# A change to a kernel

A Trainium2 kernel in Tile. Each change is traced through the code before it is run; then its result is given, and at the end why.

## The inputs

From the reference program:

~~~python
D_MODEL = 1024
BATCH = 1
SEQ = 128
DEPTH = 4
DEC_BATCH = 1
DEC_SEQ = 1024
PAST_LEN = 128
GRID_W = 64
N_MIXERS = 3
N_CONV_LAYERS = (DEPTH + 2) // 3
N_NA_LAYERS = (DEPTH + 1) // 3
N_SSD_LAYERS = DEPTH // 3
RMS_EPS = 1e-6
LN_EPS = 1e-5
CONF_WIDTH = D_MODEL
CONF_K = 31
NA_HEADS = 16
NA_HEAD_DIM = D_MODEL // NA_HEADS
NA_WIDTH = NA_HEADS * NA_HEAD_DIM
NA_KH_MAX = 8
NA_KW = 16
NA_QB = 16
NA_KB = NA_QB + NA_KW
ATTN_BLOCK = 128
NEG_INF = -1e30
SSD_INNER = 2 * D_MODEL
SSD_HEAD_DIM = 64
SSD_HEADS = SSD_INNER // SSD_HEAD_DIM
SSD_STATE = 128
SSD_GROUPS = 4
SSD_GN = SSD_GROUPS * SSD_STATE
SSD_CONV = 7
SSD_CHUNK = 128
kernel_name = "hybrid_diffusion_trunk_step"
F32 = jnp.float32
~~~

The reference program's inputs, by name, type and shape:

~~~text
x_prompt: float32 [1, 128, 1024]
x_sample: float32 [1, 1024, 1024]
cache_k: float32 [1, 1, 128, 16, 64]
cache_v: float32 [1, 1, 128, 16, 64]
state_ssm: float32 [1, 1, 2, 32, 64, 128]
c: float32 [1, 1024]
c_ctx: float32 [1024]
ada_w: float32 [4, 1024, 3072]
ada_b: float32 [4, 3072]
norm_w: float32 [4, 1024]
final_norm_w: float32 [1024]
conv_w_in: float32 [2, 1024, 3072]
conv_b_in: float32 [2, 3072]
conv_w_dw: float32 [2, 31, 1024]
conv_b_dw: float32 [2, 1024]
conv_ln_w: float32 [2, 1024]
conv_ln_b: float32 [2, 1024]
conv_w_out: float32 [2, 1024, 1024]
conv_b_out: float32 [2, 1024]
na_w_in: float32 [1, 1024, 4096]
na_rpb: float32 [1, 16, 15, 31]
na_w_out: float32 [1, 1024, 1024]
ssd_w_in: float32 [1, 1024, 5184]
ssd_w_conv: float32 [1, 7, 3072]
ssd_b_conv: float32 [1, 3072]
ssd_a_log: float32 [1, 2, 32]
ssd_dt_bias: float32 [1, 2, 32]
ssd_d: float32 [1, 32]
ssd_norm_w: float32 [1, 2048]
ssd_w_out: float32 [1, 2048, 1024]
~~~

## The kernel

This version passes the check below. Parts that the changes do not touch are left out, as marked.

~~~python
from contextlib import ExitStack
from itertools import chain
import concourse.bass as bass
import concourse.tile as tile
from concourse import mybir
from concourse.masks import make_identity
from concourse._compat import with_exitstack
F32 = mybir.dt.float32
F32R = mybir.dt.float32r
I32 = mybir.dt.int32
U8 = mybir.dt.uint8
AF = mybir.ActivationFunctionType
ALU = mybir.AluOpType
AX = mybir.AxisListType
PSUM = bass.MemoryType.PSUM
DRAM = bass.MemoryType.DRAM
P = 128
D = 1024
KT = D // P
CTX = 128
LAT = 1024
T = CTX + LAT
BW = 384
NB = T // BW
DEPTH = 4
CONV_K = 31
CPAD = CONV_K // 2
ULEN = CPAD + CTX + CPAD + LAT + CPAD
CLEN = CTX + CPAD + LAT
RMS_EPS = 1e-6
LN_EPS = 1e-5
NEG = -1e30
POOL_TAPS = 10, 10
POOL_LAST = 10, 10
STEPS_A_UNIT = 4
GENS_A_UNIT = 3
TAIL0 = ([(), (), (0,), (1,), (2,), (3,), (4,), (5, 6)], (7,), 0, 10)
TAIL3 = ([(), (), (0,), (1,), (2,), (3,), (4,), (5, 6)], (7,), 1, 10)
NCH = T // P
SH = 32
NG = 4
SCONV = 7
SPAD = SCONV // 2
SULEN = SPAD + CTX + SPAD + LAT + SPAD
SCLEN = CTX + SPAD + LAT
Z_FILL = 6
ITS_A_UNIT = 0.75
ITS_MAX = 2
W_OUT = 0, 0, 1
GATE_A_UNIT = 4
OUT_SCAN = 4
GATE_DVE = 4
YO = 3
XSD = 1
Z_UNITS = [(m, 0) for m in range(2 * KT)]
Z_UNITS += [(m, b) for m in range(2 * KT) for b in (1, 2) if b == 1 or m < 2 * KT - Z_FILL]
Z_UNITS += [(m, 2) for m in range(2 * KT - Z_FILL, 2 * KT)]
LAG = 4
# ... lines 59 to 63 left out
VEC_AT = 5
SSD_ADA = [[(2 * m, 2 * m + 1) for m in range(KT)], [(16 + m,) for m in range(KT)], [()] * KT]
XBC_ORDER = list(range(16, 20)) + list(range(16)) + list(range(20, 24))
TAIL = {0: TAIL0, 3: TAIL3}
REST = 4
VECS = [("c", KT), ("c_ctx", KT), ("ada_b", 24 * DEPTH), ("norm_w", KT * DEPTH), ("conv_b_in", 48), ("conv_b_dw", 16),
# ... lines 70 to 72 left out
VAR_MM = 2
NA_FIRST = (0, 1), (2,), (3,)
NA_NEXT = (3,), (2,), (0, 1)
NA_LAST = (2,), (), (0, 1)
STEPS_P = 15
STEPS_L = 11
def segs(b):
    return [(0, CTX, 1), (CTX, BW, 0)] if b == 0 else [(0, BW, 0)]
# ... lines 81 to 93 left out
def tok(b, s0):
    return b * BW + s0
GR, GG, GC = 16, 8, 8
GROUPS = [(0, 2), (2, 5), (5, 8)]
ROWS = [(0, 4), (4, 10), (10, 16)]
def cols_of_rows(a, b):
    return a.rearrange("p (r j c) -> p j r c", r=GR, j=GG)[:, GROUPS[b][0]:GROUPS[b][1]]
def rows_of_cols(a, b):
    return a.rearrange("p (j r c) -> p r j c", r=GR, j=GG)[:, ROWS[b][0]:ROWS[b][1]]
def like(order, a, b):
    if order is cols_of_rows:
        return a.rearrange("p (j r c) -> p j r c", r=GR, c=GC)
    return a.rearrange("p (r j c) -> p r j c", j=GG, c=GC)
def interleave(a, na, b, nb):
    done = [False, False]
    i = k = 0
    while not all(done):
        if not done[0] and (done[1] or i * nb <= k * na):
            done[0] = next(a, StopIteration) is StopIteration
            i += 1
        else:
            done[1] = next(b, StopIteration) is StopIteration
            k += 1
def part(gen, n):
    for _ in range(n):
        if next(gen, StopIteration) is StopIteration:
            return
        yield
def run(steps):
    for s in steps:
        s()
        yield
def also(a, b, n=1):
    for _ in a:
        for _ in part(b, n):
            pass
        yield
class Kern:
    def __init__(self, ctx, tc, A, O, depth):
        self.tc, self.nc, self.A, self.O = tc, tc.nc, A, O
        nc = self.nc
        self.const = ctx.enter_context(tc.tile_pool(name="const", bufs=1))
        self.blkp = ctx.enter_context(tc.tile_pool(name="blk", bufs=9))
        self.wraw = ctx.enter_context(tc.tile_pool(name="wraw", bufs=3))
        self.wsp = ctx.enter_context(tc.tile_pool(name="wsp", bufs=2))
        self.work = ctx.enter_context(tc.tile_pool(name="work", bufs=2))
        self.dram = ctx.enter_context(tc.tile_pool(name="dram", bufs=1, space=DRAM))
        self.mmp = ctx.enter_context(tc.tile_pool(name="mm", bufs=3, space=PSUM))
        self.xs = [A["x"]] + [self.dram.tile([P, KT, T], F32, name=f"xs{i}") for i in range(1, DEPTH)]
# ... lines 143 to 149 left out
    def blk(self, name, dt=F32):
        return self.blkp.tile([P, KT, BW], dt, name=name, tag="blk")
    def wk(self, tag, width=BW):
        return self.work.tile([P, 512], F32, name=tag, tag=tag, bufs=2)[:, :width]
    def mm(self, name="mm"):
        return self.mmp.tile([P, 512], F32, name=name, tag="mm")
    def setup(self):
        nc, A, const = self.nc, self.A, self.const
        self.ident = const.tile([P, P], F32, name="ident")
        make_identity(nc, self.ident)
        self.ones = const.tile([P, P], F32, name="ones")
# ... lines 161 to 165 left out
        self.vec = const.tile([P, off], F32, name="vec")
        self.load(self.vec[:, :VEC0], A["vec"][:, :VEC0])
        self.load(self.x_blk(0), self.x_in(0))
        self.sc = const.tile([P, KT, 32], F32, name="sc")
# ... lines 170 to 173 left out
        self.sel = const.tile([P, 2], F32, name="sel")
        nc.vector.tensor_reduce(
            out=self.sel, in_=self.ident.rearrange("p (g c) -> p c g", c=32)[:, 0:2, :], axis=AX.X, op=ALU.add)
        self.mod = [const.tile([P, 3 * KT, 2], F32, name=f"mod{l}") for l in range(DEPTH)]
        self.amul = [const.tile([P, KT, 2], F32, name=f"amul{l}") for l in range(DEPTH)]
    def load(self, out, in_):
        self.tc.keep_in_program_order(self.nc.sync.dma_start(out=out, in_=in_))
    def v(self, nm, i):
        o = self.voff[nm] + i
        return self.vec[:, o:o + 1]
    def ada_tile(self, l, i):
# ... lines 185 to 192 left out
        sb = self.work.tile([P, P], F32, name="ada_sb", tag="ada_sb", bufs=2)
        nc.scalar.copy(out=sb, in_=ps[:, :P])
        def end():
            self.ada_end = lambda: None
            ps2 = self.mm("ada_ps2")
            nc.tensor.matmul(ps2[:, 0:2], lhsT=sb, rhs=self.sel, start=True, stop=True)
            nc.vector.tensor_scalar(out=self.mod[l][:, i, :], in0=ps2[:, 0:2], scalar1=self.v("ada_b", l * 24 + i),
                                    scalar2=None, op0=ALU.add)
            if KT <= i < 2 * KT:
                nc.vector.tensor_scalar(out=self.amul[l][:, i - KT, :], in0=self.mod[l][:, i, :], scalar1=1.0,
                                        scalar2=self.v("norm_w", l * KT + i - KT), op0=ALU.add, op1=ALU.mult)
        self.ada_end = end
        self.defer(1, lambda: self.ada_end())
    def ada_gen(self, l, i0=0, i1=24):
        if l < self.depth:
            for i in range(i0, i1):
                self.ada_tile(l, i)
                yield
    def ada(self, l, i0, i1):
        for _ in self.ada_gen(l, i0, i1):
            pass
    def x_in(self, b):
        return self.xs[0][:, :, b * BW:(b + 1) * BW]
    def x_blk(self, b):
        self.xb.append(self.blk(f"x{b}"))
        return self.xb[b]
    def x_sums(self, b):
        self.acc.append(self.accp(b))
        for k in range(KT):
            self.sumsq(self.acc[b], self.xb[b][:, k, :], k)
    def accp(self, b):
        return self.work.tile([P, BW], F32, name=f"ssq{b}", tag="ssq", bufs=3)
    def sumsq(self, acc, x, k):
        nc = self.nc
        if k == 0:
            nc.scalar.activation(out=acc, in_=x, func=AF.Square)
        else:
            sq = self.wk("sq")
            nc.scalar.activation(out=sq, in_=x, func=AF.Square)
            nc.gpsimd.tensor_tensor(out=acc, in0=acc, in1=sq, op=ALU.add)
    def rstd(self, acc, n, eps, times=1.0):
        nc = self.nc
        ps = self.mm("st_ps")
        for j in range(3):
            nc.tensor.matmul(ps[:, j:j + 1], lhsT=acc[:, j * P:(j + 1) * P], rhs=self.ones[:, 0:1], start=True,
                             stop=True)
        return (yield from self.spread(self.rsqrt(ps[:, 0:3], n, eps), times))
    def rstd_row(self, row, n, eps):
        nc = self.nc
        ps = self.mm("st_ps")
        s = self.work.tile([P, BW], F32, name="row", tag="dg", bufs=1)
        nc.scalar.copy(out=s[0:1, :], in_=row[0:1, :])
        for j in range(3):
            nc.tensor.matmul(ps[:, j:j + 1], lhsT=s[0:1, j * P:(j + 1) * P], rhs=self.ones[0:1, 0:1], start=True,
                             stop=True)
        return (yield from self.spread(self.rsqrt(ps[:, 0:3], n, eps)))
    def rsqrt(self, x, n, eps):
        v = self.nc.vector
        t = lambda name: self.work.tile([P, 3], F32, name=name, tag=name, bufs=2)
# ... lines 252 to 262 left out
    def spread(self, y, times=1.0):
# ... lines 264 to 266 left out
        dg = self.work.tile([P, BW], F32, name="dg", tag="dg", bufs=1)
# ... lines 268 to 272 left out
        r = self.work.tile([P, BW], F32, name="rstd", tag="rstd", bufs=2)
# ... lines 274 to 332 left out
    def wload(self, i, pool=None):
        if i < len(self.specs) and i not in self.raws:
            src, width = self.specs[i]
            if pool:
                raw = pool.tile([P, KT, P], F32, name="raw0", tag="raw0", bufs=RAW0)
            else:
                raw = self.wraw.tile([P, KT, P], F32, name="raw", tag="raw")
            width = width or P
            d = self.nc.sync.dma_start(out=raw[:, :, :width], in_=src[:, :, :width])
            if i < 2 * KT + 2:
                self.tc.keep_in_program_order(d)
            self.raws[i] = raw
    def wsplit(self, i):
        if i < len(self.specs) and i not in self.split:
            nc = self.nc
            self.wload(i)
            width, raw = self.specs[i][1], self.raws.pop(i)
            wh = self.wsp.tile([P, KT, P], F32R, name="wh", tag="wh")
            wl = self.wsp.tile([P, KT, P], F32R, name="wl", tag="wl")
            s = raw[:, :, :width]
            nc.scalar.copy(out=wh[:, :, :width], in_=s)
            self.w_eng.tensor_tensor(out=wl[:, :, :width], in0=s, in1=wh[:, :, :width].bitcast(F32),
                                     op=ALU.subtract)
            self.split[i] = wh, wl
    def ahead(self, i):
        for k in (1, 2):
            if i + k not in self.split:
                self.wload(i + k)
        for k in (1, 2):
            if i + k < len(self.specs) and self.specs[i + k][1]:
                self.wsplit(i + k)
                break
    def wtake(self):
        i = self.wi
        self.wi += 1
        assert self.specs[i][1]
        self.wsplit(i)
        self.ahead(i)
        return self.split.pop(i)
    def rtake(self):
        i = self.wi
        self.wi += 1
        assert not self.specs[i][1]
        self.wload(i)
        raw = self.raws.pop(i)
        if i >= 2 * KT:
            self.ahead(i)
        return raw
    def unit(self, out, w, h, width=P, first=True, last=True):
        nc = self.nc
        (wh, wl), (hh, hl) = w, h
        for k in range(KT):
            f, l = first and k == 0, last and k == KT - 1
            nc.tensor.matmul(out, lhsT=wh[:, k, :width], rhs=hh[:, k, :], start=f, stop=False)
            nc.tensor.matmul(out, lhsT=wh[:, k, :width], rhs=hl[:, k, :], start=False, stop=False)
            nc.tensor.matmul(out, lhsT=wl[:, k, :width], rhs=hh[:, k, :], start=False, stop=l)
        self.tick()
    def defer(self, n, fn):
        self.pend.append([n, fn])
# ... lines 392 to 410 left out
    def flush(self):
        while self.trickle:
            self.trickle.pop(0)()
        while self.steps:
            self.steps.pop(0)()
        while self.pend or self.gens:
            due, self.pend = self.pend, []
            for e in due:
                e[1]()
            while self.gens:
                self.advance()
    def advance(self):
        if self.gens and next(self.gens[0], StopIteration) is StopIteration:
            self.gens.pop(0)
    def hb(self, h, b):
        while h[b] is None and self.gens:
            self.advance()
        while h[b] is None:
            self.pend.pop(0)[1]()
            while h[b] is None and self.gens:
                self.advance()
        return h[b]
    def out_begin(self, l, bias=None, pool=None):
# ... lines 434 to 437 left out
        if bias is not None:
            self.gb = self.work.tile([P, KT, 2], F32, name="gb", tag="gb", bufs=1)
# ... lines 440 to 443 left out
        if self.fin:
            self.fwp = pool
            self.fw = pool.tile([P, D], F32, name="fw", bufs=1)
            nc.scalar.dma_start(out=self.fw, in_=self.A["final_norm_w"].unsqueeze(0).broadcast_to([P, D]))
    def out_unit(self, l, m, b, w, g, xm, x0, order=None, stream=False):
# ... lines 449 to 465 left out
        xo = self.fwp.tile([P, BW], F32, name="fx", tag="fx", bufs=3) if self.fin else xm if stream else self.xb[b][:, m, :]
# ... lines 467 to 477 left out
    def out_proj(self, l, g, bias=None, order=None):
        nc = self.nc
        with self.tc.tile_pool(name="xm", bufs=2, reuse_waits="tile") as pool:
            self.out_begin(l, bias, pool)
            for grp in ((0, 1), (2,)):
                x0, x1 = (grp[0] * BW, (grp[-1] + 1) * BW) if order is None else (0, T)
                for ms in [(0, 1)] + [(m,) for m in range(2, KT)]:
                    w, xm = {}, {}
                    for m in ms:
                        w[m] = self.wtake()
                        xm[m] = pool.tile([P, x1 - x0], F32, name="xm", tag="xm", bufs=2)
# ... lines 489 to 496 left out
    def next_norm(self, l, b, x=None):
        h, x, a = self.h, x or self.xb[b], self.acc[b]
        if self.fin:
            self.defer(2, lambda: self.final_end(b, x, a))
        else:
            self.defer(1, lambda: self.gens.append(self.norm(l + 1, b, x, a, h)))
    def conv_layer(self, l, j, order):
        nc, tc, h = self.nc, self.tc, self.h
        with tc.tile_pool(name="cp", bufs=1, space=PSUM, reuse_waits="tile") as cp, ExitStack() as stack:
            cw = stack.enter_context(tc.tile_pool(name="cw", bufs=2, reuse_waits="tile"))
            close = stack.close
            up = [cw.tile([P, ULEN], F32, name=f"u{i}", bufs=1) for i in range(3)]
# ... lines 509 to 511 left out
            zd = self.dram.tile([P, KT, T], F32, name=f"zd{l}")
            def g_unit(m, b, w, sg):
                ps = self.mm("g_ps")
                self.unit(ps[:, :BW], w, self.hb(h, b))
                nc.scalar.activation(out=sg[:, b * BW:(b + 1) * BW], in_=ps[:, :BW], func=AF.Sigmoid,
                                     bias=self.v("conv_b_in", j * 24 + KT + m))
            def v_unit(m, b, w, sg, u):
                ps = self.mm("v_ps")
                self.unit(ps[:, :BW], w, self.hb(h, b))
                for s0, s1, c in segs(b):
                    o = tok(b, s0) + (CPAD if c else 2 * CPAD)
                    nc.vector.scalar_tensor_tensor(
                        out=u[:, o:o + s1 - s0], in0=ps[:, s0:s1], scalar=self.v("conv_b_in", j * 24 + m),
                        in1=sg[:, tok(b, s0):tok(b, s1)], op0=ALU.add, op1=ALU.mult)
            def z_tile(m):
                w = self.wtake()
                zt = cw.tile([P, T], F32, name="zt", tag="sg", bufs=2)
# ... lines 529 to 540 left out
            def sums(k, blocks):
                for b in blocks:
                    nc.tensor.matmul(s1[b][:, :BW], lhsT=self.ones, rhs=cb[b][:, k, :], start=(k == 0),
                                     stop=(k == KT - 1))
            tiles = conv_order(l)
            for t in tiles:
                m = t[-1]
                if t[0] == "g":
                    sg = cw.tile([P, T], F32, name="sg", tag="sg", bufs=2)
# ... lines 550 to 555 left out
                elif t[0] == "v":
# ... lines 557 to 565 left out
                    if m == 0:
                        cb += [self.blk(f"c{b}") for b in range(NB)]
                        s1 += [cp.tile([P, 512], F32, name="s1", tag="s1", bufs=2) for _ in range(2)]
# ... lines 569 to 591 left out
            with tc.tile_pool(name="lz", bufs=3, reuse_waits="tile") as self.lz:
# ... lines 593 to 596 left out
    def conv_norm(self, cp, b, j, c, s1, sums, zd, g):
        nc = self.nc
        if b == VAR_MM:
            self.var = cp.tile([P, 3 * 512], F32, name="var", tag="ca", bufs=1)
        if b < 2:
            sums(KT - 1, (b,))
        else:
            s1.append(cp.tile([P, 512], F32, name="s1", tag="s1", bufs=2))
            for k in range(KT):
                sums(k, (b,))
        mu = self.work.tile([P, BW], F32, name="mu", tag="rstd", bufs=2)
# ... lines 608 to 618 left out
        for k in range(KT):
            z = self.lz.tile([P, BW], F32, name="zk", tag="zk", bufs=3)
# ... lines 621 to 630 left out
    def dwconv(self, cw, cp, u, cb, j, m, order, split=False):
        nc = self.nc
        wt = lambda t: self.v("conv_w_dw", (j * CONV_K + t) * KT + m)
        ca = cp.tile([P, 3 * 512], F32, name="ca", tag="ca", bufs=1)[:, :CLEN]
        pa = cw.tile([P, CLEN], F32, name="pa", tag="pa", bufs=1)
        np_ = (POOL_LAST if m == KT - 1 else POOL_TAPS)[j]
        nd = CONV_K - np_
        def views(b):
            if b is None:
                return [lambda a: a]
            if order is None:
                return [lambda a: a[:, tok(b, 0) + (CPAD if b else 0):tok(b, BW) + CPAD]]
            lat = lambda a: a[:, CTX + CPAD:].rearrange("p (r x) -> p r x", r=GR)[
                :, :, GROUPS[b][0] * GC:GROUPS[b][1] * GC]
            return ([] if b else [lambda a: a[:, :CTX]]) + [lat]
        def pool(f, t):
            u_t, p = f(u[:, t:t + CLEN]), f(pa)
            if t == nd:
                nc.scalar.activation(out=p, in_=u_t, func=AF.Identity, scale=wt(t),
                                     bias=self.v("conv_b_dw", j * KT + m))
                return
            pt = f(cw.tile([P, CLEN], F32, name="pt", tag="pt", bufs=2))
            nc.scalar.activation(out=pt, in_=u_t, func=AF.Copy, scale=wt(t))
            nc.gpsimd.tensor_tensor(out=p, in0=p, in1=pt, op=ALU.add)
        def dve(f, t):
            u_t, c = f(u[:, t:t + CLEN]), f(ca)
            if t == 0:
                nc.vector.tensor_scalar(out=c, in0=u_t, scalar1=wt(t), scalar2=None, op0=ALU.mult)
            else:
                nc.vector.scalar_tensor_tensor(out=c, in0=u_t, scalar=wt(t), in1=c, op0=ALU.mult, op1=ALU.add)
        def end(b):
            for s0, s1, w in segs(b):
                i = slice(tok(b, s0) + (0 if w else CPAD), tok(b, s1) + (0 if w else CPAD))
                o, a0, a1 = cb[b][:, m, s0:s1], ca[:, i], pa[:, i]
                if order is not None and not w:
                    o = like(order, o, b)
                    a0, a1 = (order(a[:, CTX + CPAD:], b) for a in (ca, pa))
                nc.vector.tensor_tensor(out=o, in0=a0, in1=a1, op=ALU.add)
        def steps(b):
            out = []
            for i in range(nd):
                out += [lambda f=f, t=i: dve(f, t) for f in views(b)]
                for q in range(i * np_ // nd, (i + 1) * np_ // nd):
                    out += [lambda f=f, t=nd + q: pool(f, t) for f in views(b)]
            return out + [lambda c=c: end(c) for c in (range(NB) if b is None else (b,))]
        return [steps(b) for b in (range(NB) if split else (None,))]
    def na_layer(self, l, j):
        nc, tc, h = self.nc, self.tc, self.h
        with tc.tile_pool(name="nw", bufs=2, reuse_waits="tile") as nw, \
                tc.tile_pool(name="np", bufs=2, space=PSUM, reuse_waits="tile") as npp:
# ... lines 681 to 684 left out
            ck = self.wraw.tile([P, KT, P], F32, name="ck", tag="raw")
# ... lines 686 to 692 left out
            self.ks = nw.tile([P, 2, T], F32R, name="ks", tag="ks", bufs=1)
            self.qd = nw.tile([P, 2, T], F32R, name="qd", tag="qd", bufs=1)
            self.ql = nw.tile([P, T], F32R, name="ql", tag="ql", bufs=1)
            od = self.dram.tile([P, KT, T], F32, name=f"od{l}")
            g, og = [None] * NB, [None] * NB
            prev = None
            for p in range(KT):
                st = {}
                proj = self.na_proj(nw, p, l, j, st, prev)
                if prev is None:
# ... lines 703 to 705 left out
                    self.zero = self.bt[:, 2560:2560 + P]
                    nc.gpsimd.memset(self.zero, 0.0)
                    for n in range(3):
                        self.load_bias(0, n)
# ... lines 710 to 718 left out
    def na_tail(self, od, og, g):
        for b in range(NB):
            og[b] = self.blk(f"og{b}")
            g[b] = self.blk(f"gh{b}", F32R), self.blk(f"gl{b}", F32R)
            self.na_split(od, og, g, b, 0, KT - 1)
            yield
    def na_split(self, od, og, g, b, k0, k1):
        nc = self.nc
        nc.sync.dma_start(out=og[b][:, k0:k1, :], in_=od[:, k0:k1, b * BW:(b + 1) * BW])
        for k in range(k0, k1):
            self.split_to(g[b], k, og[b][:, k, :])
    def split_to(self, g, k, x):
        nc, (gh, gl) = self.nc, g
        nc.scalar.copy(out=gh[:, k, :], in_=x)
        (nc.vector if k == KT - 1 else nc.gpsimd).tensor_tensor(out=gl[:, k, :], in0=x, in1=gh[:, k, :].bitcast(F32),
                                                                op=ALU.subtract)
    def stack_keys(self, ps, ks, lo):
        nc = self.nc
        for hd, hs in enumerate((slice(0, 64), slice(64, 128))):
            nc.scalar.copy(out=ks[hs, hd], in_=ps[hs])
            nc.vector.tensor_tensor(out=lo[hs], in0=ps[hs], in1=ks[hs, hd].bitcast(F32), op=ALU.subtract)
        nc.sync.dma_start(out=ks[64:128, 0].bitcast(F32), in_=lo[0:64].bitcast(F32))
        nc.sync.dma_start(out=ks[0:64, 1].bitcast(F32), in_=lo[64:128].bitcast(F32))
    def stack_queries(self, ps, qd, ql):
        nc = self.nc
        for hd, hs in enumerate((slice(0, 64), slice(64, 128))):
            nc.scalar.mul(qd[hs, hd], ps[hs], 0.125)
            nc.vector.scalar_tensor_tensor(out=ql[hs], in0=ps[hs], scalar=0.125, in1=qd[hs, hd].bitcast(F32),
                                           op0=ALU.mult, op1=ALU.subtract)
        nc.sync.dma_start(out=qd[64:128, 0].bitcast(F32), in_=qd[0:64, 0].bitcast(F32))
        nc.sync.dma_start(out=qd[0:64, 1].bitcast(F32), in_=qd[64:128, 1].bitcast(F32))
    def load_bias(self, p, part):
        s0, s1 = ((0, 512), (512, 896), (896, 1280))[part]
        self.nc.sync.dma_start(out=self.bt[:, :2560].rearrange("p (h n) -> p h n", h=2)[:, :, s0:s1],
                               in_=self.A["na_bias"][0, p][:, :, s0:s1])
    def na_proj(self, nw, p, l, j, st, last):
        nc, h = self.nc, self.h
        zt = nw.tile([P, T], F32, name="zt", tag="zt", bufs=2)
        vk = nw.tile([P, T // P, P], F32, name="vk", tag="vk", bufs=2)
# ... lines 758 to 761 left out
        def unit(i, b, w):
# ... lines 763 to 773 left out
            elif i == 3:
                for s0, s1, c in segs(b):
# ... lines 776 to 778 left out
                    th = th2[b % 2][:, s0:s1]
                    nc.scalar.activation(out=th, in_=ps[:, s0:s1], func=AF.Tanh, scale=0.5)
                    nc.scalar.activation(out=th, in_=th, func=AF.Copy, scale=0.5, bias=0.5)
                    th = th if c else like(cols_of_rows, th, b)
                    nc.vector.tensor_tensor(out=o, in0=th, in1=a, op=ALU.mult)
# ... lines 784 to 787 left out
        def cache(n, t):
            nc.sync.dma_start(out=self.O[n][0, j, :, 2 * p:2 * p + 2, :].rearrange("t h d -> t (h d)"), in_=t)
        def turn_k():
            tp = self.mm("tr_ps")
            nc.tensor.transpose(tp[:, :P], kx, self.ident)
            nc.vector.tensor_copy(out=kc, in_=tp[:, :P])
            cache(2, kc)
        def tr(b, vt):
            tp = self.mm("tr_ps")
            for q in range(3):
                nc.tensor.transpose(tp[:, q * P:(q + 1) * P], vt[:, q * P:(q + 1) * P], self.ident)
            nc.vector.tensor_copy(out=vk[:, 3 * b:3 * b + 3, :],
                                  in_=tp[:, :BW].rearrange("p (q c) -> p q c", q=3))
            if b == 0:
                cache(3, vk[:, 0, :])
        def units(cols, order):
            w = {i: self.wtake() for i in cols}
            for b, i in order:
                while i < 2 and last and last["scored"] < min(3 * b + 2, GG - 1):
                    yield
                unit(i, b, w[i])
                yield
# ... lines 810 to 817 left out
    def na_attn(self, nw, npp, p, st, od, cv, cks):
# ... lines 819 to 824 left out
        for n, i in enumerate(tiles):
# ... lines 826 to 834 left out
            if i in (-1, 0, 4):
                ot, g0 = npp.tile([P, 512], F32, name="ot", tag="ot", bufs=1), i
            for m, jk in enumerate(wins):
                for hd in range(2):
                    hs = slice(64 * hd, 64 * hd + 64)
                    v = cv[:, p * P + 64 * hd:p * P + 64 * hd + 64] if jk is None else vk[:, jk, hs]
                    nc.tensor.matmul(ot[hs, (i - g0) * P:(i - g0 + 1) * P], lhsT=v,
                                     rhs=pts[hd][:, m * P:(m + 1) * P], start=(m == 0), stop=(m == len(wins) - 1))
            if i == -1:
# ... lines 844 to 850 left out
    def na_scores(self, nw, npp, p, i, st, cks):
        nc, qs = self.nc, slice((i + 1) * P, (i + 2) * P)
        s_ps = [npp.tile([P, 512], F32, name="s_ps", tag="s", bufs=2) for _ in range(2)]
# ... lines 854 to 865 left out
        for hd in range(2):
            for m, pt in enumerate(parts):
                nc.tensor.matmul(pt[hd][0], lhsT=self.qd[:, hd, qs], rhs=pt[hd][1], start=not m, stop=False)
        for hd, hs in enumerate((slice(0, 64), slice(64, 128))):
            for m, pt in enumerate(parts):
                nc.tensor.matmul(pt[hd][0], lhsT=self.ql[hs, qs], rhs=pt[hd][1][hs], start=False,
                                 stop=m == len(parts) - 1)
        st["scored"] = i
        out = []
        for hd in range(2):
            b = self.zero if o is None else self.bt[:, 1280 * hd + o:1280 * hd + o + n]
            sb = self.wk("nt", 512)
            mx = nw.tile([P, 1], F32, name="mx", tag="mx", bufs=4)
            nc.vector.tensor_tensor_reduce(out=sb[:, :n], in0=s_ps[hd][:, :n], in1=b, op0=ALU.add, op1=ALU.max,
                                           scale=1.0, scalar=-3e38, accum_out=mx)
            nm = nw.tile([P, 1], F32, name="nm", tag="nm", bufs=4)
# ... lines 882 to 886 left out
    def na_softmax(self, nw, sc):
        nc = self.nc
        sb, nm, n, wins = sc
        pr = self.wk("sq", 512)
        sm = nw.tile([P, 1], F32, name="sm", tag="sm", bufs=4)
        nc.scalar.activation(out=pr[:, :n], in_=sb[:, :n], func=AF.Exp, bias=nm, accum_out=sm)
        rc = nw.tile([P, 1], F32, name="rc", tag="rc", bufs=4)
        nc.vector.reciprocal(out=rc, in_=sm)
        nc.vector.tensor_scalar(out=pr[:, :n], in0=pr[:, :n], scalar1=rc, scalar2=None, op0=ALU.mult)
        return pr
    def na_transpose(self, nw, npp, hd, pr, n):
        nc = self.nc
        t_ps = npp.tile([P, 512], F32, name="t_ps", tag="t", bufs=2)
        for c in range(n // P):
            nc.tensor.transpose(t_ps[:, c * P:(c + 1) * P], pr[:, c * P:(c + 1) * P], self.ident)
        pt = nw.tile([P, 512], F32, name="pt", tag="pt", bufs=2)
        if hd:
            nc.vector.tensor_copy(out=pt[:, :n], in_=t_ps[:, :n])
        else:
            nc.scalar.copy(out=pt[:, :n], in_=t_ps[:, :n])
        return pt
    def ssd_layer(self, l, j):
        nc, tc = self.nc, self.tc
        dr = lambda name, shape: self.dram.tile(shape, F32, name=name)
        self.xtok, self.zch, self.bch = (dr("ssd_xtok", [NCH, P, NG, 640]), dr("ssd_zch", [P, 2 * KT, T]),
                                         dr("ssd_bch", [P, 2 * NG, T]))
        self.rows, self.hbs = dr("ssd_rows", [2, NCH, SH, P]), dr("ssd_hb", [NCH, P, NG, 512])
        with tc.tile_pool(name="ss", bufs=1, reuse_waits="tile") as ss:
            self.al, self.wst, self.cd, self.ea = (ss.tile([P, NCH, 2, SH], F32, name=n)
                                                   for n in ("al", "wst", "cd", "ea"))
            self.dtb = ss.tile([P, NCH, SH], F32, name="dtb")
            self.dsk = ss.tile([P, SH], F32, name="dsk")
            self.below = ss.tile([P, P], U8, name="below")
            with tc.tile_pool(name="s1", bufs=2, reuse_waits="tile") as s1, \
                    tc.tile_pool(name="s1p", bufs=1, space=PSUM, reuse_waits="tile") as s1p:
                self.ssd_xbc(s1, s1p, j, self.ssd_dt(s1, s1p, j))
# ... lines 923 to 925 left out
            with tc.tile_pool(name="s3", bufs=2, reuse_waits="tile") as s3, \
                    tc.tile_pool(name="s3p", bufs=2, space=PSUM, reuse_waits="tile") as s3p:
                misc = self.blk("misc").rearrange("p k c -> p (k c)")
                self.hf = misc[:, :2 * D].rearrange("p (g c) -> p g c", g=NG)
                for k in range(NG):
                    self.ssd_state0(s3.tile([P, 4, P], F32, name="st0", tag="yo", bufs=YO),
                                    s3p.tile([P, 512], F32, name="st0_ps", tag="st", bufs=2), j, 0, k, self.hf[:, k, :])
# ... lines 933 to 937 left out
                self.col = [s3.tile([P, 3], F32, name="col", tag="col", bufs=NB) for _ in range(NB)]
# ... lines 939 to 951 left out
                self.out_begin(l, pool=s3)
                self.w_eng = nc.gpsimd if W_OUT[0] else nc.vector
                for _ in gate:
                    pass
# ... lines 956 to 958 left out
                self.gens.append(gated(2))
                self.w_eng = nc.gpsimd if W_OUT[1] else nc.vector
                for _ in self.ssd_out(l, 1, g, s3):
                    pass
                for b in range(NB - 1):
                    self.next_norm(l, b, self.again(s3, l + 1, b))
                self.w_eng = nc.gpsimd if W_OUT[2] else nc.vector
                for _ in self.ssd_out(l, 2, g, s3):
                    pass
                self.next_norm(l, 2)
                self.w_eng = nc.gpsimd
    def again(self, pool, l, b):
        def load(k):
            x = pool.tile([P, BW], F32, name="xk", tag="xm", bufs=4)
            self.nc.sync.dma_start(out=x, in_=self.xs[l][:, k, b * BW:(b + 1) * BW])
            return x
        return load
    def ssd_out(self, l, b, g, pool):
        for m in range(KT):
            w = [self.wtake(), self.wtake()]
            xm = pool.tile([P, BW], F32, name="xm", tag="xm", bufs=4)
            self.nc.sync.dma_start(out=xm, in_=self.xs[l][:, m, b * BW:(b + 1) * BW])
            self.out_unit(l, m, b, w, self.hb(g, b), xm, b * BW, stream=(b < NB - 1))
            for i in SSD_ADA[b][m]:
                self.ada(l + 1, i, i + 1)
            yield
    def ssd_dt(self, s1, s1p, j):
        nc, A, h = self.nc, self.A, self.h
        N = NCH * 2 * SH
        db = s1.tile([2 * SH, 1], F32, name="db", bufs=1)
        nc.scalar.dma_start(out=db, in_=A["ssd_dt_bias"][j].rearrange("d (h o) -> (d h) o", o=1))
        aa = s1.tile([P, 2 * SH], F32, name="aa", bufs=1)
        nc.scalar.dma_start(out=aa, in_=A["ssd_a_log"][j].rearrange("d h -> (d h)").unsqueeze(0)
                            .broadcast_to([P, 2 * SH]))
        nc.scalar.activation(out=aa, in_=aa, func=AF.Exp)
        nc.vector.tensor_scalar(out=aa, in0=aa, scalar1=-1.0, scalar2=None, op0=ALU.mult)
        nc.scalar.dma_start(out=self.dsk, in_=A["ssd_d"][j].unsqueeze(0).broadcast_to([P, SH]))
        tri = []
        for i in range(2):
            t = s1.tile([P, P], F32, name=f"tri{i}", bufs=1)
            nc.gpsimd.affine_select(out=t, in_=self.ones, pattern=[[1 - 2 * i, P]], compare_op=ALU.is_ge, fill=0.0,
                                    base=0, channel_multiplier=2 * i - 1)
            tri.append(t)
        msk = s1.tile([P, P], F32, name="msk", bufs=1)
        nc.vector.tensor_tensor(out=msk, in0=self.ones, in1=tri[0], op=ALU.subtract)
        nc.vector.tensor_copy(out=self.below, in_=msk)
        tmp = self.blk("dtt").rearrange("p k c -> p (k c)")
        x, e, s, p, dt = (tmp[:, i * N:(i + 1) * N] for i in range(5))
        dr = self.blk("dtr").rearrange("p k c -> p (k c)")[:2 * SH, :T]
        w = self.wtake()
        for b in range(NB):
            ps = self.mm("dt_ps")
            self.unit(ps[:2 * SH, :BW], w, self.hb(h, b), 2 * SH)
            nc.scalar.activation(out=dr[:, b * BW:(b + 1) * BW], in_=ps[:2 * SH, :BW], func=AF.Identity, bias=db)
            yield
        for c0, n in ((0, 8), (8, 1)):
            ps = s1p.tile([P, 512], F32, name="dt_tp", tag="tp", bufs=2)
# ... lines 1016 to 1020 left out
        nc.vector.scalar_tensor_tensor(out=e, in0=x, scalar=-1.0, in1=x, op0=ALU.mult, op1=ALU.max)
        nc.scalar.activation(out=e, in_=e, func=AF.Exp, scale=-1.0)
        nc.vector.tensor_scalar(out=s, in0=e, scalar1=2.0, scalar2=None, op0=ALU.add)
        nc.vector.reciprocal(out=s, in_=s)
# ... lines 1025 to 1031 left out
        nc.vector.scalar_tensor_tensor(out=dt, in0=x, scalar=0.0, in1=p, op0=ALU.max, op1=ALU.add)
        v3 = lambda a: a.rearrange("p (c n) -> p c n", c=NCH)
        v4 = lambda a: a.rearrange("p (c d n) -> p c d n", c=NCH, d=2)
        da = e
        nc.vector.tensor_copy(out=self.dtb, in_=v4(dt)[:, :, 1, :])
        nc.vector.tensor_tensor(out=v3(da), in0=v3(dt), in1=aa.unsqueeze(1).broadcast_to([P, NCH, 2 * SH]),
                                op=ALU.mult)
        nc.vector.tensor_scalar(out=s, in0=dt, scalar1=1e-37, scalar2=None, op0=ALU.max)
        nc.scalar.activation(out=s, in_=s, func=AF.Ln)
        yield
        for d in range(2):
            dad = v4(da)[:, :, d, :]
            pa, pt = (s1p.tile([P, 512], F32, name=f"{q}_ps", tag="tp", bufs=2) for q in ("a", "tot"))
            n = NCH * SH
            nc.tensor.matmul(pa[:, :n], lhsT=tri[d], rhs=dad, start=True, stop=True)
            nc.tensor.matmul(pt[:, :n], lhsT=self.ones, rhs=dad, start=True, stop=True)
            pa3, pt3 = (a[:, :n].rearrange("p (c n) -> p c n", c=NCH) for a in (pa, pt))
            nc.vector.tensor_tensor(out=self.al[:, :, d, :], in0=pa3, in1=v4(s)[:, :, d, :], op=ALU.subtract)
            nc.scalar.activation(out=self.cd[:, :, d, :], in_=pt3, func=AF.Exp)
            nc.scalar.activation(out=self.ea[:, :, d, :], in_=pa3, func=AF.Exp)
            nc.vector.tensor_copy(out=v4(x)[:, :, d, :], in_=pt3)
            nc.vector.tensor_tensor(out=v4(x)[:, :, d, :], in0=v4(x)[:, :, d, :], in1=pa3, op=ALU.subtract)
        nc.scalar.activation(out=x, in_=x, func=AF.Exp)
        nc.vector.tensor_tensor(out=self.wst.rearrange("p c d n -> p (c d n)"), in0=x, in1=dt, op=ALU.mult)
        for c0 in range(0, NCH, 3):
            yield
            ps = s1p.tile([P, 512], F32, name="at_ps", tag="tp", bufs=2)
            for q in range(3):
                for d in range(2):
                    nc.tensor.matmul(ps[32 * d:32 * d + 32, q * P:(q + 1) * P], lhsT=v4(da)[:, c0 + q, d, :],
                                     rhs=tri[d], start=True, stop=True)
            at = s1.tile([2 * SH, 3, P], F32, name="at", tag="at", bufs=2)
            nc.vector.tensor_copy(out=at.rearrange("p q c -> p (q c)"), in_=ps[:2 * SH, :BW])
            for d in range(2):
                nc.scalar.dma_start(out=self.rows[d, c0:c0 + 3].rearrange("c h i -> h c i"),
                                    in_=at[32 * d:32 * d + 32])
    def ssd_xbc(self, s1, s1p, j, dt):
        nc, h = self.nc, self.h
        ub = [s1.tile([P, SULEN], F32, name=f"ub{i}", bufs=1) for i in range(2)]
        for u in ub:
            nc.gpsimd.memset(u, 0.0)
        def unit(b, w, u):
            ps = self.mm("x_ps")
            self.unit(ps[:, :BW], w, self.hb(h, b))
            for s0, s1_, c in segs(b):
                o = tok(b, s0) + (SPAD if c else 2 * SPAD)
                nc.scalar.copy(out=u[:, o:o + s1_ - s0], in_=ps[:, s0:s1_])
        def swish(m, ca):
            xo = s1.tile([P, T], F32, name="xo", tag="xo", bufs=2)
            for o0, o1, i0 in ((0, CTX, 0), (CTX, T, CTX + SPAD)):
                nc.scalar.activation(out=xo[:, o0:o1], in_=ca[:, i0:i0 + o1 - o0], func=AF.Silu,
                                     bias=self.v("ssd_b_conv", j * 24 + m))
            if m >= 16:
                nc.sync.dma_start(out=self.bch[:, m - 16, :], in_=xo)
            if m < 20:
                xt = s1.tile([P, NCH, P], F32, name="xtk", tag="xtk", bufs=1)
                for b in range(NB):
                    self.defer(1 + b, lambda b=b: turn(m, b, xo, xt))
        def turn(m, b, xo, xt):
            ps = s1p.tile([P, 512], F32, name="xt_ps", tag="tp", bufs=2)
            for q in range(3):
                nc.tensor.transpose(ps[:, q * P:(q + 1) * P], xo[:, (3 * b + q) * P:(3 * b + q + 1) * P], self.ident)
            nc.scalar.copy(out=xt[:, 3 * b:3 * b + 3, :], in_=ps[:, :BW].rearrange("p (q c) -> p q c", q=3))
            if b == NB - 1 and m % 4 == 3 and m < 16:
                self.defer(2, lambda: self.slow.append(back(m // 4)))
            if b == NB - 1:
                g, o = (m // 4, (m % 4) * P) if m < 16 else (m - 16, 512)
                nc.sync.dma_start(out=self.xtok[:, :, g, o:o + P].rearrange("c t n -> t c n"), in_=xt)
        def back(g):
            if g == 0:
                self.bk = [self.blk(f"bk{i}").rearrange("p k c -> p (k c)") for i in range(2)]
            yield from self.ssd_back(s1p, j, g)
        for n, m in enumerate(XBC_ORDER):
# ... lines 1105 to 1119 left out
            ca = s1p.tile([P, 3 * 512], F32, name="sca", tag="sca", bufs=1)[:, :SCLEN]
# ... lines 1121 to 1132 left out
    def ssd_z(self, j):
        nc, h = self.nc, self.h
        for n, (m, b) in enumerate(Z_UNITS):
            if not n or m != Z_UNITS[n - 1][0]:
                w = self.wtake()
            zt = self.wk("nt")
            ps = self.mm("sz_ps")
            self.unit(ps[:, :BW], w, self.hb(h, b))
            nc.scalar.activation(out=zt, in_=ps[:, :BW], func=AF.Tanh, scale=0.5)
            nc.vector.scalar_tensor_tensor(out=zt, in0=zt, scalar=1.0, in1=ps[:, :BW], op0=ALU.add, op1=ALU.mult)
            nc.sync.dma_start(out=self.zch[:, m, b * BW:(b + 1) * BW], in_=zt)
            yield
    def ssd_state0(self, st, ps, j, d, g, hs):
        nc = self.nc
        src = self.A["state_ssm"][0, j, d].rearrange("(k h) p n -> (h p) k n", h=2)
        nc.sync.dma_start(out=st, in_=src[:, 4 * g:4 * g + 4, :])
        for q in range(4):
            nc.tensor.transpose(ps[:, q * P:(q + 1) * P], st[:, q, :], self.ident)
        nc.vector.tensor_copy(out=hs, in_=ps)
    def xs_dt(self, eng, xs, xb, c, g, d):
        eng.tensor_tensor(out=xs.rearrange("p (h q) -> p h q", q=64),
                          in0=xb[:, 0:512].rearrange("p (h q) -> p h q", q=64),
                          in1=self.wst[:, c, d, 8 * g:8 * g + 8].unsqueeze(2).broadcast_to([P, 8, 64]), op=ALU.mult)
    def step_state(self, hs, g, c, d, st):
        nc = self.nc
        v = hs.rearrange("p (h q) -> p h q", q=64)
        nc.gpsimd.tensor_tensor(out=v, in0=v,
                                in1=self.cd[:, c, d, 8 * g:8 * g + 8].unsqueeze(2).broadcast_to([P, 8, 64]),
                                op=ALU.mult)
        nc.vector.tensor_tensor(out=hs, in0=hs, in1=st, op=ALU.add)
    def load_xb(self, xb, c, g):
        self.nc.sync.dma_start(out=xb, in_=self.xtok[c, :, g, :])
    def ssd_back(self, pp, j, g):
        nc = self.nc
        bk = self.bk
        xbs, xss = ([bk[0][:, o + i * n:o + i * n + n] for i in range(2)] for o, n in ((0, 640), (1280, 512)))
        hs, st = bk[0][:, 2304 + 0:2816], bk[1][:, 0:512].rearrange("p (q n) -> p q n", q=4)
        sos = [bk[1][:, 512 + i * 512:1024 + i * 512] for i in range(2)]
        ps = lambda: pp.tile([P, 512], F32, name="bk_ps", tag="tp", bufs=2)
        self.ssd_state0(st, ps(), j, 1, g, hs)
        for n, c in enumerate(range(NCH - 1, 0, -1)):
            nc.sync.dma_start(out=self.hbs[c, :, g, :], in_=hs)
            if c == 1:
                break
            xb, xs = xbs[n % 2], xss[n % 2]
            self.load_xb(xb, c, g)
            self.xs_dt(nc.gpsimd, xs, xb, c, g, 1)
            yield
            p = ps()
            nc.tensor.matmul(p, lhsT=xb[:, 512:640], rhs=xs, start=True, stop=True)
            self.step_state(hs, g, c, 1, p)
        xb = xbs[1]
        self.load_xb(xb, 0, g)
        for d in range(2):
            self.xs_dt(nc.gpsimd, xss[d], xb, 0, g, d)
        yield
        for d in range(2):
# ... lines 1190 to 1196 left out
    def ssd_scan(self, s3, s3p, its):
        nxt = self.ssd_decay(s3, s3p, *its[0], 0)
        for n, (c, g) in enumerate(its):
            cur = nxt
            if n + 1 < len(its):
                nxt = self.ssd_decay(s3, s3p, *its[n + 1], n + 1)
            self.ssd_y(s3, s3p, c, g, cur, self.tt[n % 2])
            yield
            if n % 12 == 11:
                self.ssd_sums(c // 3)
    def ssd_decay(self, s3, s3p, c, g, n):
        nc = self.nc
        cs, hs = slice(c * P, (c + 1) * P), slice(8 * g, 8 * g + 8)
        t = lambda name, shape, bufs: s3.tile(shape, F32, name=name, tag=name, bufs=bufs)
        v = lambda a: a.rearrange("p (h i) -> p h i", h=8)
        wide = lambda a, n: a.unsqueeze(2).broadcast_to([P, 8, n])
        xb = t("xbt", [P, 640], 2)
        self.load_xb(xb, c, g)
# ... lines 1215 to 1217 left out
        for d in range(2):
            nc.sync.dma_start(out=r[d], in_=self.rows[d, c, hs].rearrange("h i -> (h i)").unsqueeze(0)
                              .broadcast_to([P, D]))
        hb = None
        if c:
            hb = t("hb", [P, 512], 2)
            nc.sync.dma_start(out=hb, in_=self.hbs[c, :, g, :])
        sp = s3p.tile([P, 512], F32, name="sp", tag="s", bufs=1)
        nc.tensor.matmul(sp[:, :P], lhsT=bc[:, 0, :], rhs=bc[:, 1, :], start=True, stop=True)
        for d, eng in ((1, nc.gpsimd), (0, nc.vector)):
            eng.tensor_tensor(out=v(r[d]), in0=v(r[d]), in1=wide(self.al[:, c, d, hs], P), op=ALU.subtract)
        nc.vector.copy_predicated(v(r[0]), self.below.unsqueeze(1).broadcast_to([P, 8, P]), v(r[1]))
        nc.scalar.activation(out=r[0], in_=r[0], func=AF.Exp)
        junk = t("junk", [P, P], 1)
        sd = t("sd", [P, 1], 2)
        nc.vector.tensor_tensor_reduce(out=junk, in0=sp[:, :P], in1=self.ident, op0=ALU.mult, op1=ALU.add, scale=1.0,
                                       scalar=0.0, accum_out=sd)
        co = t("co", [P, 8], 2)
        nc.vector.scalar_tensor_tensor(out=co, in0=self.dtb[:, c, hs], scalar=sd, in1=self.dsk[:, hs], op0=ALU.mult,
                                       op1=ALU.add)
        xd = t("xd", [P, 512], 1)
        nc.gpsimd.tensor_tensor(out=xd.rearrange("p (h q) -> p h q", q=64),
                                in0=xb[:, 0:512].rearrange("p (h q) -> p h q", q=64), in1=wide(co, 64), op=ALU.mult)
        m = v(r[0])
        nc.vector.tensor_tensor(out=m, in0=m, in1=sp[:, :P].unsqueeze(1).broadcast_to([P, 8, P]), op=ALU.mult)
        xs = None
        if 0 < c < NCH - 1:
            xs = t("xsd", [P, 512], XSD)
            self.xs_dt(nc.vector, xs, xb, c, g, 0)
        return xb, hb, m, bc[:, 1, :], xd, xs
    def ssd_y(self, s3, s3p, c, g, cur, tt):
        nc = self.nc
        xb, hb, m, ct, xd, xs = cur
        y = s3p.tile([P, 512], F32, name="y_ps", tag="y", bufs=2)
        if c:
            for d, (hs, t) in enumerate(((self.hf[:, g, :], tt[0]), (hb, tt[1]))):
                ps = s3p.tile([P, 512], F32, name="g_ps", tag="st", bufs=2)
                nc.tensor.matmul(ps, lhsT=ct, rhs=hs, start=True, stop=True)
                nc.vector.tensor_tensor(
                    out=t.rearrange("p (h q) -> p h q", q=64), in0=ps.rearrange("p (h q) -> p h q", q=64),
                    in1=self.ea[:, c, d, 8 * g:8 * g + 8].unsqueeze(2).broadcast_to([P, 8, 64]), op=ALU.mult)
        def turn(a, first, last):
            for k in range(4):
                ks = slice(k * P, (k + 1) * P)
                nc.tensor.matmul(y[:, ks], lhsT=a[:, ks], rhs=self.ident, is_transpose=True, start=(first and k == 0),
                                 stop=(last and k == 3))
# ... lines 1264 to 1273 left out
        if xs is not None:
            ps = s3p.tile([P, 512], F32, name="sf_ps", tag="st", bufs=2)
            nc.tensor.matmul(ps, lhsT=xb[:, 512:640], rhs=xs, start=True, stop=True)
            self.step_state(self.hf[:, g, :], g, c, 0, ps)
        yo = s3.tile([P, 4, P], F32, name="yo", tag="yo", bufs=YO)
# ... lines 1279 to 1283 left out
        if not g and not i:
            self.sqs = s3.tile([P, 3, 512], F32, name="sqs", tag="sqs", bufs=1)
        acc, yo = self.sqs[:, i, :], yo.rearrange("p q c -> p (q c)")
        if not g:
            nc.scalar.activation(out=acc, in_=yo, func=AF.Square)
        else:
            sq = self.wk("sq", 512)
            nc.scalar.activation(out=sq, in_=yo, func=AF.Square)
            nc.gpsimd.tensor_tensor(out=acc, in0=acc, in1=sq, op=ALU.add)
    def ssd_sums(self, b):
        nc = self.nc
        ps = self.mm("sq_ps")
        for i in range(3):
            for q in range(4):
                nc.tensor.matmul(ps[:, i:i + 1], lhsT=self.sqs[:, i, q * P:(q + 1) * P], rhs=self.ones[:, 0:1],
                                 start=(q == 0), stop=(q == 3))
        nc.vector.tensor_copy(out=self.col[b], in_=ps[:, 0:3])
    def ssd_gated(self, pool, j, b, g):
# ... lines 1302 to 1305 left out
        for k in range(2 * KT):
# ... lines 1307 to 1309 left out
            y = pool.tile([P, BW], F32, name="pk", tag="xm", bufs=4)
# ... lines 1311 to 1313 left out
            nc.scalar.copy(out=gh, in_=y)
            (nc.vector if k % GATE_DVE == 1 else nc.gpsimd).tensor_tensor(out=gl, in0=y, in1=gh.bitcast(F32),
                                                                          op=ALU.subtract)
            yield
        g[b] = out
    def final_turn(self, m, b, x):
        nc = self.nc
        ps = self.mm("yps")
        for j in range(3):
            nc.tensor.transpose(ps[:, j * P:(j + 1) * P], x[:, j * P:(j + 1) * P], self.ident)
        y = self.xb[b].rearrange("p k c -> p (k c)").rearrange("p (j d) -> p j d", j=3)
        nc.vector.tensor_tensor(out=y[:, :, m * P:(m + 1) * P], in0=ps[:, :BW].rearrange("p (j c) -> p j c", j=3),
                                in1=self.fw[:, m * P:(m + 1) * P].unsqueeze(1).broadcast_to([P, 3, P]), op=ALU.mult)
# ... lines 1327 to 1344 left out
        def loads(a, b):
            for i in range(a, b):
                self.wload(i, pool if i < 2 * KT else None)
        def steps(b, n):
            for _ in part(norms[b], n):
                pass
        def load(i):
            loads(i, i + 1)
            if i == VEC_AT:
                self.load(self.vec[:, VEC0:], self.A["vec"][:, VEC0:])
            if i == X1_AT:
                self.load(self.x_blk(1), self.x_in(1))
            if i == W0_AT:
                self.wload(2 * KT)
            if i == 2 * KT - 1:
                self.wload(2 * KT + 1)
                self.load(self.x_blk(2), self.x_in(2))
        for i in range(RAW0):
            load(i)
        def turn(b):
            self.x_sums(b)
            norms.append(self.norm(0, b, self.xb[b], self.acc[b], self.h))
# ... lines 1367 to 1386 left out
    def run(self):
        with self.tc.tile_pool(name="xt", bufs=1, reuse_waits="tile") as pool:
# ... lines 1389 to 1400 left out
_INS = ['vec', 'x', 'cache_k', 'cache_v', 'state_ssm', 'ada_w', 'final_norm_w', 'conv_w_in', 'conv_w_out', 'na_w_in', 'na_bias',
        'na_w_out', 'ssd_w_in', 'ssd_a_log', 'ssd_dt_bias', 'ssd_d', 'ssd_w_out']
_OUTS = [((1, 128, 1024), 'float32'), ((1, 1024, 1024), 'float32'), ((1, 1, 128, 16, 64), 'float32'),
         ((1, 1, 128, 16, 64), 'float32'), ((1, 1, 2, 32, 64, 128), 'float32')]
@with_exitstack
def trunk_kernel(ctx: ExitStack, tc: tile.TileContext, A, O, depth=DEPTH):
    Kern(ctx, tc, A, O, depth).run()
# ... lines 1408 to 1427 left out
    def tiles(w, kt=KT):
        *lead, k, n = w.shape
        w = np.concatenate([w, np.zeros((*lead, k, -n % P), w.dtype)], axis=-1)
        w = w.reshape(*lead, k // (kt * P), kt, P, -1, P)
        return np.moveaxis(w, (-5, -2, -3, -4, -1), (-5, -4, -3, -2, -1))
# ... lines 1433 to 1440 left out
def kernel(**inputs):
# ... lines 1442 to 1448 left out
    for name in _INS:
        a = _np.ascontiguousarray(laid[name])
        arrays[f"in_{name}"] = a
        args[name] = nc.dram_tensor(f"in_{name}", a.shape, _mybir.dt.from_np(a.dtype), kind="ExternalInput").ap()
    outs = [nc.dram_tensor(f"out_{i}", shape, _mybir.dt.from_np(_np.dtype(dt)), kind="ExternalOutput").ap()
# ... lines 1454 to 1459 left out
~~~

## The check

Each version is built for the chip and then run in the instruction-level simulator with its race detector on. The run must end, and the outputs must be finite and agree with the reference within bounds. A version can fail by a data race, a semaphore race, a deadlock, NaN or inf, wrong values, a read of memory that it has not written, or a refusal by the build. The simulator fills memory that was never written with NaN and refuses most reads of bytes that still belong to an earlier tile. Tile gives a tile its slot at its first write; tiles of one tag take their slots in the order in which the code first writes them, while other ready work may be reordered; a deadlock over slots is found when the kernel is built.

## Change 1, to the kernel above

~~~diff
--- before.py
+++ after.py
@@ -912,8 +912,8 @@
                                          dr("ssd_bch", [P, 2 * NG, T]))
         self.rows, self.hbs = dr("ssd_rows", [2, NCH, SH, P]), dr("ssd_hb", [NCH, P, NG, 512])
         with tc.tile_pool(name="ss", bufs=1, reuse_waits="tile") as ss:
-            self.al, self.wst, self.cd, self.ea = (ss.tile([P, NCH, 2, SH], F32, name=n)
-                                                   for n in ("al", "wst", "cd", "ea"))
+            self.nal, self.wst, self.cd, self.ea = (ss.tile([P, NCH, 2, SH], F32, name=n)
+                                                   for n in ("nal", "wst", "cd", "ea"))
             self.dtb = ss.tile([P, NCH, SH], F32, name="dtb")
             self.dsk = ss.tile([P, SH], F32, name="dsk")
             self.below = ss.tile([P, P], U8, name="below")
@@ -1046,7 +1046,7 @@
             nc.tensor.matmul(pa[:, :n], lhsT=tri[d], rhs=dad, start=True, stop=True)
             nc.tensor.matmul(pt[:, :n], lhsT=self.ones, rhs=dad, start=True, stop=True)
             pa3, pt3 = (a[:, :n].rearrange("p (c n) -> p c n", c=NCH) for a in (pa, pt))
-            nc.vector.tensor_tensor(out=self.al[:, :, d, :], in0=pa3, in1=v4(s)[:, :, d, :], op=ALU.subtract)
+            nc.vector.tensor_tensor(out=self.nal[:, :, d, :], in0=v4(s)[:, :, d, :], in1=pa3, op=ALU.subtract)
             nc.scalar.activation(out=self.cd[:, :, d, :], in_=pt3, func=AF.Exp)
             nc.scalar.activation(out=self.ea[:, :, d, :], in_=pa3, func=AF.Exp)
             nc.vector.tensor_copy(out=v4(x)[:, :, d, :], in_=pt3)
@@ -1224,8 +1224,10 @@
             nc.sync.dma_start(out=hb, in_=self.hbs[c, :, g, :])
         sp = s3p.tile([P, 512], F32, name="sp", tag="s", bufs=1)
         nc.tensor.matmul(sp[:, :P], lhsT=bc[:, 0, :], rhs=bc[:, 1, :], start=True, stop=True)
-        for d, eng in ((1, nc.gpsimd), (0, nc.vector)):
-            eng.tensor_tensor(out=v(r[d]), in0=v(r[d]), in1=wide(self.al[:, c, d, hs], P), op=ALU.subtract)
+        for d in (1, 0):
+            for q in range(8):
+                e = r[d][:, q * P:(q + 1) * P]
+                nc.scalar.activation(out=e, in_=e, func=AF.Identity, bias=self.nal[:, c, d, 8 * g + q:8 * g + q + 1])
         nc.vector.copy_predicated(v(r[0]), self.below.unsqueeze(1).broadcast_to([P, 8, P]), v(r[1]))
         nc.scalar.activation(out=r[0], in_=r[0], func=AF.Exp)
         junk = t("junk", [P, P], 1)
~~~

### Trace

1. The hunks in order.
 - `ssd_layer`: the tile `al` in pool `ss` becomes `nal`, with the same shape [P, NCH, 2, SH] and bufs=1.
 - `ssd_dt`: the subtract swaps operands, `in0=v4(s)[:, :, d, :]` (SBUF), `in1=pa3` (PSUM, tag "tp" of `s1p`), and the output is `self.nal[:, :, d, :]`.
 - `ssd_decay`: two wide tensor_tensor subtracts, one on GpSimd (d=1) and one on VectorE (d=0), become 16 ScalarE activations, Identity with a [P,1] bias, in place on 128-column slices of `r[d]`.

2. Names. Readers of the old `self.al` in print: only the subtract in `ssd_decay`, which is replaced. `ssd_back` and `ssd_y` have left-out lines (1190 to 1196, 1264 to 1273). Could those use `self.al`? The backward pass uses `self.wst` and `self.cd`, and `ssd_y` uses `self.ea`; the decay matrix is finished in `ssd_decay`. No printed line needs `al` elsewhere. The class defines no other `nal` in print.

3. Sign. Before: al = pa − s, with s = ln(max(dt, 1e-37)), and r[d] = rows − al. After: nal = s − pa, and r[d] = rows + nal = rows − pa + s. Rounded subtraction is exactly antisymmetric, so nal = −al bit for bit. An activation computes func(scale·in + bias), with scale taken as 1 by default; other calls such as `AF.Identity, bias=db` rely on the same default. With scale 1 the fused multiply-add rounds once, the same value as the subtraction. Does the Identity table disturb large inputs? The Trainium skill gives identity a budget of 1 ULP, so the result stays inside tolerance.

4. The `ssd_dt` operand. `tensor_tensor` on VectorE with one PSUM input, `pa3`, and one SBUF input. One PSUM tensor input is allowed; the position is swapped only. A line below already has in0 SBUF and in1=pa3 in `v4(x) ... in1=pa3`, so the placement has a twin. The output has three dims [P, NCH, SH], strided as before.

5. Index match. `self.al[:, c, d, hs]` with hs = slice(8g, 8g+8), widened to [P, 8, 128]: head q of the group applies to v(r[d])[:, q, :], which is columns q·128 to q·128+127. New: e = `r[d][:, q * P:(q + 1) * P]`, bias column 8g+q. Trips: g=0, q=0 gives columns 0:128 and bias 0; g=2, q=3 gives 384:512 and bias 19; g=3, q=7 gives 896:1024 and bias 31, the last of SH=32. The slice `8*g+q : 8*g+q+1` on nal leaves [P, 1] after integer c and d. That is the shape of a bias operand, in SBUF, fp32.

6. Form of `r[d]`. Lines 1215 to 1217 are left out, so the allocation of `r` is unseen. The printed uses are `out=r[d]` with a source broadcast to [P, D], `v(r[d])` rearranging "p (h i)" with h=8, and `nc.scalar.activation(out=r[0], in_=r[0])`. Hence each r[d] is a two-dimensional [P, 1024] operand; slicing columns `[:, q*P:(q+1)*P]` fits that. If r[d] were an access pattern rather than a tile, the slicing still works as on `xb[:, 512:640]`.

7. Order around the new activations. Writers before: the two sync DMAs into `r[d]`; each slice reads a part of that, which Tile tracks as a dependency on the DMA. After: `copy_predicated` on VectorE writes v(r[0]) and reads v(r[1]), and must wait for all 16 activations; the tracking goes by tile access, so the wait falls on ScalarE's last one. Then `activation(out=r[0], func=AF.Exp)` waits on VectorE. In place with identical input and output patterns, each element is read before its own write. Adjacent slices are disjoint. No data race is seen.

8. The removed engine waits. GpSimd previously waited for the r[1] DMA; this instruction is gone and its wait with it. The next GpSimd op, the `xd` product, needs `co` and `xb`, each tracked on its own. The slot release of `r` for the next iteration, if its unseen allocation gives it a slot each trip, depends on all accessors, now the ScalarE ones among them. No explicit semaphores exist to miscount.

9. Deadlock over slots. No tile is added or re-ordered by the change: the tags `xbt`, `hb`, `s`, `junk`, `sd`, `co`, `xd` have the same first writes in the same order. ScalarE receives 16 more instructions per (c, g). With the schedule one decay ahead, could ScalarE's queue block on r[1] while something r needs sits behind on ScalarE? r waits for its DMA, which waits for the earlier readers: for r[1] the `copy_predicated`, for r[0] the `m` reads of `ssd_y` on TensorE, likely two trips earlier, all earlier in program order. Those need activations of earlier trips, earlier on ScalarE. Acyclic.

10. Activation tables. Identity is filler present in each set, so Identity beside Exp needs no switch; values are unaffected anyway.

11. NaN. For masked entries, rows + nal could be large positive in the unselected triangle, but copy_predicated replaces the same elements as before, prior to Exp. s is bounded below by ln(1e-37) ≈ −85, finite. `nal` is written for d=0 and 1 over all c and heads in `ssd_dt`, before the scan reads it.

12. Weighing. The riskiest new access is the `r[d][:, q * P:(q + 1) * P]` slice with its [P,1] bias; step 6 closes it by `out=r[0], in_=r[0]` and the [P, D] load, and step 5 by the index trips. The remaining doubt is an unseen use of `self.al`. The forecast is that the version passes, slower on ScalarE.

Verdict before the run: it passes the check (chance of passing: 92 in 100).

### Result

The version passed the check. It also gave the right result on a Trainium2 chip.

## Why change 1 passed

A near version produced NaN or inf:

~~~text
NonfiniteError: dt.float32@rw1_17079_set+128:[[3072, 128], [1, 128]]_acted has 3852 nonfinite elements, 23.5107421875%
~~~

From that version to this one:

~~~diff
--- before.py
+++ after.py
@@ -1228,6 +1228,7 @@
             for q in range(8):
                 e = r[d][:, q * P:(q + 1) * P]
-                nc.scalar.activation(out=e, in_=e, func=AF.Exp, bias=self.nal[:, c, d, 8 * g + q:8 * g + q + 1])
+                nc.scalar.activation(out=e, in_=e, func=AF.Identity, bias=self.nal[:, c, d, 8 * g + q:8 * g + q + 1])
         nc.vector.copy_predicated(v(r[0]), self.below.unsqueeze(1).broadcast_to([P, 8, P]), v(r[1]))
+        nc.scalar.activation(out=r[0], in_=r[0], func=AF.Exp)
         junk = t("junk", [P, P], 1)
         sd = t("sd", [P, 1], 2)
~~~

The order of exponential and mask could most easily have broken. `nc.vector.copy_predicated` builds one matrix in `r[0]`: entries of `r[1]` where `self.below` is set, entries of `r[0]` elsewhere. Each half keeps one triangle of its array; in the other triangle the sum of row and `self.nal` can be large and positive. This version adds the bias with `AF.Identity`, which leaves those sums finite, lets `copy_predicated` discard them, and only then runs `nc.scalar.activation(out=r[0], in_=r[0], func=AF.Exp)`.

The near version put `AF.Exp` in the sliced activation, before the mask, and had no later Exp. Its message counts 3852 nonfinite elements in a 128 by 128 access, which is 23.51% of 16384. That is the shape of one slice `e`; its row step of 3072 is wider than the 1024 columns of `r[d]`, and the allocation of `r` is not printed, so the name `rw1` does not tell which half it was. The simulator stopped at that output. Whether the predicated copy would then have removed every such value was not run.

The rest follows from the code. `nal` is the exact negative of the old `al`, so adding it equals the old subtraction, and column `8 * g + q` matches the 128 columns of head q. The Trainium skill gives ACTIVATE as func(scale·in + bias), with a per-partition bias operand allowed. The chip run agrees.

The trace in hindsight. The forecast was right. Step 11 decided it: the unselected triangle can hold large positive sums, and they are dropped "prior to Exp". The near run shows this was the live danger; step 12 instead named the column slice with its bias as the riskiest access. Steps 8 and 9 rest on guesses, in "The slot release of `r`" and "two trips earlier": the allocation of `r` and the matmuls that read `m` are in left-out lines. Step 6 infers the form of `r[d]` from its printed uses. The result settles the open doubt of step 2, an unseen reader of `self.al`, and the form of `r[d]`.

To carry over. When a subtraction that feeds a masked exponential moves to ScalarE as a bias, check that the exponential still comes after the mask, since the discarded triangle can overflow and the simulator rejects a nonfinite value on the way.
